# A change to a kernel

A Trainium2 kernel in Tile for eight cores. Each change is traced through the code before it is run; then its result is given, and at the end why.

## The inputs

From the reference program:

~~~python
D_MODEL = 2048
BATCH = 1
SEQ = 256
DEPTH = 1
GRID_W = 64
NA_HEADS = 16
NA_HEAD_DIM = 64
NA_WIDTH = NA_HEADS * NA_HEAD_DIM
WIN_ROWS = 8
WIN_COLS = 16
F_GROUPS = 4
F_GROUP_DIM = 256
F_WIDTH = F_GROUPS * F_GROUP_DIM
MIX_IN_WIDTH = 3 * NA_WIDTH + F_WIDTH
N_BRANCHES = 2
N_GROUPS = 4
EXPERTS_PER_GROUP = 8
N_EXPERTS = N_GROUPS * EXPERTS_PER_GROUP
TOP_K = 2
D_EXPERT = 512
EXPERT_BLOCK = 128
N_MOD = 6
EPS = 1e-6
NEG_INF = -1e30
kernel_name = 'hybrid_na_fnet_hmoe_encoder'
_drawn_inputs = setup_float32
def setup_float32(seed: int = 0) -> dict:
    key = jax.random.key(0)
    ks = jax.random.split(key, 24)
    L, D = DEPTH, D_MODEL
    return {
        'x': _normal(ks[0], (BATCH, SEQ, D), 1.0),
        'c': _normal(ks[1], (BATCH, D), 1.0),
        'norm1_g': 1.0 + _normal(ks[2], (L, D), 0.02),
        'norm2_g': 1.0 + _normal(ks[3], (L, D), 0.02),
        'ada_w': _normal(ks[4], (L, D, N_MOD * D), 0.5 * D ** -0.5),
        'ada_b': _normal(ks[5], (L, N_MOD * D), 0.02),
        'mix_in_w': _normal(ks[6], (L, D, MIX_IN_WIDTH), D ** -0.5),
        'na_rpb': _normal(ks[7], (L, NA_HEADS, 2 * WIN_ROWS - 1, 2 * WIN_COLS - 1), 0.1),
        'na_out_w': _normal(ks[8], (L, NA_WIDTH, D), NA_WIDTH ** -0.5),
        'fourier_out_w': _normal(ks[9], (L, F_WIDTH, D), F_WIDTH ** -0.5),
        'branch_gate_w': _normal(ks[10], (L, D, N_BRANCHES * D), D ** -0.5),
        'branch_gate_b': _normal(ks[11], (L, N_BRANCHES * D), 0.02),
        'mix_out_w': _normal(ks[12], (L, D, D), D ** -0.5),
        'router_group_w': _normal(ks[13], (L, D, N_GROUPS), D ** -0.5),
        'router_group_b': _normal(ks[14], (L, N_GROUPS), 0.01),
        'router_expert_w': _normal(ks[15], (L, D, N_EXPERTS), D ** -0.5),
        'router_expert_b': _normal(ks[16], (L, N_EXPERTS), 0.01),
        'expert_w_gate': _normal(ks[17], (L, N_EXPERTS, D, D_EXPERT), D ** -0.5),
        'expert_w_up': _normal(ks[18], (L, N_EXPERTS, D, D_EXPERT), D ** -0.5),
        'expert_w_down': _normal(ks[19], (L, N_EXPERTS, D_EXPERT, D), D_EXPERT ** -0.5),
        'final_g': 1.0 + _normal(ks[20], (D,), 0.02),
    }
def setup_float32(seed=0):
    import zlib
    import numpy as np
    out = dict(_drawn_inputs(seed))
    spreads = {}
    factors = {'norm1_g': 8.0,
     'norm2_g': 6.378,
     'ada_b': 3.294,
     'na_rpb': 8.0,
     'branch_gate_b': 8.0,
     'router_group_b': 8.0,
     'router_expert_b': 8.0,
     'final_g': 2.879}
    for name, (base, spread) in spreads.items():
        noise = np.random.default_rng([zlib.crc32(name.encode()), seed]).standard_normal(out[name].shape)
        drawn = base * np.exp(spread * noise) if base else spread * noise
        out[name] = jnp.asarray(drawn.astype(out[name].dtype))
    for name, factor in factors.items():
        out[name] = (out[name] * factor).astype(out[name].dtype)
    return out
def setup_inputs():
    return {k: jnp.asarray(v).astype(jnp.bfloat16) for k, v in setup_float32(0).items()}
~~~

## The kernel

This version passes the check below. Parts that the changes do not touch are left out, as marked.

~~~python
import ml_dtypes
import numpy as np
import concourse.bass as bass
from concourse.libnrt import PhysicalAddress
from concourse.replica_groups import get_dma_mask_from_physical, logical_to_physical_core_id
from concourse import mybir
C = ("core_a", "core_b", "hbm")
GROUPS = [list(range(8))]
BF, F16, F32 = mybir.dt.bfloat16, mybir.dt.float16, mybir.dt.float32
ACT = mybir.ActivationFunctionType
ALU = mybir.AluOpType
AX = mybir.AxisListType
ET = mybir.EngineType
EPS = 1e-6
D = 2048
CAP = 64
KB = 1024
def input_shard_spec():
    return {
        "na_rpb": (None, C, None, None),
        "na_out_w": (None, None, C),
        "fourier_out_w": (None, None, C),
        "mix_out_w": (None, None, C),
        "router_group_w": (None, C, None),
        "router_expert_w": (None, C, None),
        "expert_w_gate": (None, C, None, None),
        "expert_w_up": (None, C, None, None),
        "expert_w_down": (None, C, None, None),
    }
def _tables():
    col = np.arange(128) % 64
    cs = np.clip(col - 8, 0, 48)
    ok = (col[None, :64] >= cs[:, None]) & (col[None, :64] < cs[:, None] + 16)
    mask = np.where(ok, 0.0, -1e30).astype(np.float32)
    return mask[::-1].astype(ml_dtypes.bfloat16)
def kernel(tc, ins, outs):
# ... lines 37 to 40 left out
    SYNC = mybir.DependencyInfo(mybir.DependencyClass.Sync, mybir.DependencyReason.DATA)
    with (
        tc.sbuf_pool(name="big", bufs=1) as big,
        tc.sbuf_pool(name="ms", bufs=1) as ms,
        tc.tile_pool(name="dr", bufs=1, space=bass.MemoryType.DRAM) as drp,
        tc.psum_pool(name="pp", bufs=6) as pp,
        tc.psum_pool(name="pq", bufs=1) as pqp,
        tc.manual_schedule(),
    ):
        def bt(name, shape, dt, off):
            return big.tile(shape, dt, name=name, offset=off * KB)
        def mt(name, shape, dt):
            return ms.tile(shape, dt, name=name)
        npb = [0]
        def ps(shape, dt=F32):
            npb[0] += 1
            return pp.tile(shape, dt, name=f"ps{npb[0]}", tag="b")
# ... lines 58 to 76 left out
        def rsqrt_act(ss, n):
            nr[0] += 1
            y = mt(f"ry{nr[0]}", [128, n], F32)
            nc.scalar.activation(y[:], ss, ACT.Sqrt, scale=1.0 / D, bias=epc[:])
            nc.vector.reciprocal(y[:], y[:])
            return y
# ... lines 83 to 85 left out
        def wdma(o, i, depth=4, swap=False):
            n = o.shape[1] // 2
            for j, sl in enumerate((slice(0, n), slice(n, 2 * n))):
                src = i[:, bass.ds((other if j else side) * n, n)] if swap else i[:, sl]
                ins_ = nc.sync.dma_start(out=o[:, sl], in_=src)
                if len(hist) >= depth:
                    tc.add_manual_dep(ins_.ins, hist[-depth].ins.name, SYNC, reason="pace")
                hist.append(ins_)
        def kp(ap):
            return ap.rearrange("(k p) f -> p k f", p=128)
        def allgather(dst, src, pat):
            with tc.collective(replica_groups=GROUPS, shared_outs=[dst], sems=1) as cc:
                inc = cc.remote_dma_broadcast_einops(dst, src, remote_sem=cc.sems[0], repeat=pat)
                cc.wait_inc(cc.sems[0], inc, acquire=[dst])
# ... lines 100 to 117 left out
        pd = drp.tile([2, 1024], BF, name="pd")
# ... lines 119 to 127 left out
        ada = ins["ada_w"][0]
        def load256(name, src, off, swap=False):
            w = bt(name, [128, 16, 256], BF, off)
            src = kp(src)
            for hf in range(2):
                wdma(w[:, hf * 8:hf * 8 + 8, :], src[:, bass.ds((other if hf else side) * 8, 8) if swap else slice(hf * 8, hf * 8 + 8), :])
            return w
        def load_ada(name, piece, off):
            return load256(name, ada[:, bass.ds(pid * 256 + piece * D, 256)], off)
# ... lines 137 to 172 left out
        idf = mt("idf", [128, 128], F32)
        idb = mt("idb", [128, 128], BF)
        tab = mt("tab", [128, 512], F16)
        id16, rev16, tri16, one16 = (tab[:, 128 * i:128 * i + 128] for i in range(4))
        nc.vector.tensor_scalar(idb[:], t16[:, 0:128], t16[:, 128:129], None, ALU.is_equal)
        nc.vector.tensor_scalar(idf[:], t16[:, 0:128], t16[:, 128:129], None, ALU.is_equal)
        nc.vector.tensor_scalar(id16, t16[:, 0:128], t16[:, 128:129], None, ALU.is_equal)
# ... lines 180 to 194 left out
        pvb = ps([128, 48], BF)
        nc.tensor.transpose(pvb[:], vb[:], idb[0:48, 0:48])
        pva = ps([128, 128], BF)
        nc.tensor.transpose(pva[:], va[:], idb[:])
        vbt = mt("vbt", [128, 3, 16], F32)
        nc.vector.tensor_copy(vbt[:].rearrange("p a b -> p (a b)"), pvb[:])
# ... lines 201 to 207 left out
        for g in range(4):
            pt = ps([128, 4, 256], BF)
            for t in range(2):
                for a in range(4):
                    k = 4 * g + a
                    nc.tensor.transpose(pt[:, a, t * 128:t * 128 + 128], x[:, t, k * 128:k * 128 + 128], idb[:])
            xT.append(pt)
        rs = rsqrt_act(ss[:], 2)
# ... lines 216 to 239 left out
        def gemv_cols(wa, wb):
            p = ps([128, 4, 2])
            first = True
            for i, w in enumerate((wa, wb)):
                for k in range(16):
                    for j in range(2):
                        nc.tensor.matmul(p[:, i * 2 + j, :], w[:, k, j * 128:j * 128 + 128], chl[:, k, :],
                                         start=first, stop=(i == 1 and k == 15 and j == 1), skip_group_check=True)
                        first = False
            return p
        def mod_pair(p, dst, piece_sc, piece_sh, gain):
            m4 = mt(f"m4_{piece_sc}", [128, 2, 2], F32)
            nc.vector.tensor_reduce(m4[:].rearrange("p a b -> p (a b)"), p[:], AX.X, ALU.add)
            t2 = mt(f"m2_{piece_sc}", [128, 2], F32)
            nc.vector.tensor_tensor(t2[:], m4[:, 0, :], own[:, piece_sc, :], ALU.add)
            nc.vector.scalar_tensor_tensor(dst[:, 0:2], t2[:], 1.0, gain, ALU.add, ALU.mult)
            nc.vector.tensor_tensor(dst[:, 2:4], m4[:, 1, :], own[:, piece_sh, :], ALU.add)
        pg = gemv_cols(w_sc1, w_sh1)
        def scale_x(g):
            nc.vector.tensor_tensor(xr[:, bass.ds((other if g // 2 else side) * 8 + (g % 2) * 4, 4), :], xT[g][:], rsb[:].broadcast_to([128, 4, 256]), ALU.mult)
# ... lines 260 to 264 left out
        def warm(n, after=None):
            p = ps([128, 512])
            if after is not None:
                nc.tensor.matmul(p[:, 0:2], idf[:], after, start=True, stop=True)
            for i in range(n):
                nc.tensor.matmul(p[:], id16, tab[:], start=True, stop=True)
# ... lines 271 to 274 left out
        def make_h(hf):
            nc.vector.tensor_copy(modl[:, 4 * hf:4 * hf + 4, :], modall[:, bass.ds((other if hf else side) * 4, 4), :])
            for g in range(4 * hf, 4 * hf + 4):
                sl = slice(2 * g, 2 * g + 2)
                for a in range(2):
                    k = 2 * g + a
                    nc.vector.tensor_scalar(xr[:, k, :], xr[:, k, :], modl[:, g, a:a + 1], modl[:, g, 2 + a:3 + a], ALU.mult, ALU.add)
                nc.scalar.copy(hhi[:, sl, :], xr[:, sl, :])
        make_h(0)
        for g in range(4):
            sl = slice(2 * g, 2 * g + 2)
            eng = nc.vector if g >= 2 else nc.gpsimd
            eng.tensor_tensor(hlo[:, sl, :], xr[:, sl, :], hhi[:, sl, :], ALU.subtract)
        half = bass.ds((pid % 2) * 128, 128)
        for i in range(2):
# ... lines 290 to 296 left out
        block = tc.collective(replica_groups=GROUPS, shared_outs=[rqk[:], rvu[:], ag1_f], sems=3)
# ... lines 298 to 300 left out
        def proj(p, w, h, first, last):
            for k in range(8):
                for j in range(2):
                    nc.tensor.matmul(p[:, j, :], w[:, k, j * 128:j * 128 + 128], h[:, k, :], start=(first and k == 0 and j == 0),
                                     stop=(last and k == 7 and j == 1), skip_group_check=True)
        for k in range(8):
            for p, w in ((pq, wq), (pk, wk)):
                for j in range(2):
                    nc.tensor.matmul(p[:, j, :], w[:, k, j * 128:j * 128 + 128], hhi[:, k, :], start=(k == 0 and j == 0), stop=False, skip_group_check=True)
        proj(pq, wq, hlo, False, True)
        proj(pk, wk, hlo, False, True)
        sc = [ps([128, 2, 256]) for _ in range(2)]
        for h in range(2):
            for t in range(2):
                nc.tensor.matmul(sc[h][:, t, :], rev16, bm[:, h, 128 - 128 * t:384 - 128 * t], start=(t == 0), stop=False, skip_group_check=True)
        proj(pu, wu, hhi, True, True)
        for k in range(8):
            for t in range(2):
                nc.tensor.matmul(pv[:, t, :], hhi[:, k, t * 128:t * 128 + 128], wv[:, k, :], start=(k == 0 and t == 0), stop=(k == 7 and t == 1), skip_group_check=True)
        sqk = bt("sqk", [128, 2, 256], F32, 170)
        svu = bt("svu", [128, 768], F16, 174)
# ... lines 322 to 343 left out
        for t in range(2):
            for h in range(2):
                hs = slice(64 * h, 64 * h + 64)
                nc.tensor.matmul(sc[h][:, t, :], qk[hs, 0, t * 128:t * 128 + 128], qk[hs, 1, :], start=False, stop=True, skip_group_check=True)
        make_h(1)
        for h in range(2):
# ... lines 350 to 368 left out
        def gate(b, j):
            p = ps([128, 256])
            for k in range(16):
                nc.tensor.matmul(p[:], bg[b][:, k, j * 128:j * 128 + 128], hhi[:, k, :], start=(k == 0), stop=(k == 15))
            nc.scalar.activation(gt[:, b, j, :], p[:], ACT.Tanh, scale=0.5, bias=hb[:, b * 2 + j:b * 2 + j + 1])
        gate(0, 0)
        po = ps([128, 256])
        s1 = ms.tile([128, 2, 256], F16, name="s1", tag="s", bufs=2)
# ... lines 377 to 386 left out
        py = ps([128, 256])
# ... lines 388 to 394 left out
        for b, j in ((1, 0), (0, 1), (1, 1)):
            gate(b, j)
        gbc = mt("gbc", [128, 2, 256], F32)
        gbc = mt("gbc", [128, 2, 256], F32)
        grow = [None, None]
        def gemv_rows(w, i):
            p = ps([2, 256])
            for k in range(16):
                nc.tensor.matmul(p[:], chl[:, k, :], w[:, k, :], start=(k == 0), stop=(k == 15))
            grow[i] = bt(f"grow{i}", [2, 256], F32, 42 if i == 0 else 47)
            nc.vector.tensor_copy(grow[i][:], p[:])
        def gate_bcast(i, f):
            p = ps([128, 256])
            nc.tensor.matmul(p[:], onf[0:2, :], grow[i][:], start=True, stop=False)
            nc.tensor.matmul(p[:], one16[0:1, :], gb[:, i, :], start=False, stop=True)
            nc.scalar.mul(gbc[:, i, :], p[:], f)
        s2 = ms.tile([128, 2, 256], F16, name="s2", tag="s", bufs=2)
        ab = bt("ab", [128, 2, 256], F32, 40)
        for j in range(2):
            p = ps([128, 2, 256])
            for b in range(2):
                for r in range(8):
                    nc.tensor.matmul(p[:, b, :], wno[b][:, r, j * 128:j * 128 + 128], ag1[:, r, b, :], start=(r == 0), stop=(r == 7))
            nc.vector.scalar_tensor_tensor(ab[:], gt[:, :, j, :], 1.0, p[:], ALU.add, ALU.mult)
            nc.vector.tensor_tensor(s2[:, j, :], ab[:, 0, :], ab[:, 1, :], ALU.add)
        ag2 = bt("ag2", [128, 8, 2, 256], F16, 148)
        allgather(ag2[:].rearrange("p r a b -> p r (a b)"), s2[:].rearrange("p a b -> p (a b)"), "R p f -> S p R f")
        gemv_rows(w_g1, 0)
        gate_bcast(0, 0.5)
        pfr = ps([128, 292])
        nc.tensor.matmul(pfr[:], one16[0:1, :], frow[:], start=True, stop=True)
        nc.scalar.copy(frb[:], pfr[:])
        rp = mt("rp", [128, 79], F32)
        nc.vector.memset(rp[:, 78:79], 0.0)
        mod_pair(gemv_cols(w_sc2, w_sh2), rp[:, 74:78], 4, 3, own2[:, 1, :])
        x1 = mt("x1", [128, 2, 256], F32)
        px = ps([128, 2, 256])
        for t in range(2):
            for k in range(16):
                r, j = divmod(k, 2)
                nc.tensor.matmul(px[:, t, :], ag2[:, r, j, t * 128:t * 128 + 128], wout[:, k, :], start=(k == 0), stop=(k == 15))
        wrf = mt("wrf", [128, 2, 36], F32)
        nc.vector.tensor_copy(wrf[:], wr[:])
        pc0 = ps([36, 1])
        for j in range(2):
            nc.tensor.matmul(pc0[:], wrf[:, j, :], rp[:, 76 + j:77 + j], start=(j == 0), stop=(j == 1))
        nc.vector.tensor_copy(rp[0:36, 78:79], pc0[:])
        nc.vector.tensor_tensor(x1[:], px[:], gbc[:, 0:1, :].broadcast_to([128, 2, 256]), ALU.mult)
        nc.vector.tensor_tensor(x1[:], x1[:], xs[:], ALU.add)
        s3 = ms.tile([128, 512], F16, name="s3", tag="s", bufs=2)
        nc.vector.tensor_copy(s3[:], x1[:].rearrange("p t f -> p (t f)"))
        junk = bt("junk", [128, 256], F32, 47)
        for t in range(2):
            nc.scalar.activation(junk[:], x1[:, t, :], ACT.Square, accum_out=rp[:, 72 + t:73 + t])
        xaT = bt("xaT", [128, 2, 256], F32, 44)
        pt = ps([128, 2, 256])
        for j in range(2):
            for t in range(2):
                nc.tensor.transpose(pt[:, j, t * 128:t * 128 + 128], x1[:, t, j * 128:j * 128 + 128], idf[:])
            nc.vector.tensor_scalar(xaT[:, j, :], pt[:, j, :], rp[:, 74 + j:75 + j], None, ALU.mult)
        pl = ps([128, 2, 36])
        for t in range(2):
            for j in range(2):
                nc.tensor.matmul(pl[:, t, :], xaT[:, j, t * 128:t * 128 + 128], wrf[:, j, :], start=(j == 0), stop=(j == 1))
        nc.vector.tensor_copy(rp[:, 0:72], pl[:].rearrange("p t f -> p (t f)"))
        agx = bt("agx", [128, 8, 2, 256], F16, 156)
        agr = bt("agr", [128, 8, 79], F32, 164)
        agx_f = agx[:].rearrange("p r a b -> p r (a b)")
        with tc.collective(replica_groups=GROUPS, shared_outs=[agx_f, agr[:]], sems=2) as cc:
            i1 = cc.remote_dma_broadcast_einops(agx_f, s3[:], remote_sem=cc.sems[0], repeat="R p f -> S p R f")
            i2 = cc.remote_dma_broadcast_einops(agr[:], rp[:], remote_sem=cc.sems[1], repeat="R p f -> S p R f")
            cc.wait_inc(cc.sems[1], i2, acquire=[agr[:]])
            cc.wait_inc(cc.sems[0], i1, acquire=[agx_f])
        once = [168, 172, 176, 180]
        ring = list(range(0, 140, 4))
        ring = ring[:10] + ring[12:]
        nch = [0]
        def chunk(shape, src):
            i = nch[0]
            nch[0] += 1
            w = bt(f"ch{i}", shape, BF, once[i] if i < 4 else ring[(i - 4) % len(ring)])
            wdma(w[:], src)
            return w
        chunks = []
        for e in range(4):
            wg, wu_ = kp(ins["expert_w_gate"][0, e]), kp(ins["expert_w_up"][0, e])
            wd = ins["expert_w_down"][0, e].rearrange("(k p) f -> p k f", p=128)
            gu = []
            for kc in range(4):
                sl = slice(kc * 4, kc * 4 + 4)
                gu.append((chunk([128, 4, 512], wg[:, sl, :]), chunk([128, 4, 512], wu_[:, sl, :])))
            chunks.append((gu, [chunk([128, D], wd[:, f, :]) for f in range(4)]))
        S = mt("S", [128, 75], F32)
        nc.vector.tensor_reduce(S[:, 72:74], agr[:, :, 72:74].rearrange("p r f -> p f r"), AX.X, ALU.add)
        nc.vector.tensor_reduce(S[:, 74:75], agr[:, :, 78:79].rearrange("p r f -> p f r"), AX.X, ALU.add)
        scol = mt("scol", [36, 128], F32)
        nc.scalar.copy(scol[:], S[0:36, 74:75].broadcast_to([36, 128]))
        pcst = ps([128, 36])
        nc.tensor.matmul(pcst[:], scol[:], idf[0:36, 0:36], start=True, stop=True)
        nc.vector.tensor_reduce(S[:, 0:72], agr[:, :, 0:72].rearrange("p r f -> p f r"), AX.X, ALU.add)
        r2 = rsqrt(S[:, 72:74], 2)
        cst = mt("cst", [128, 36], F32)
        nc.vector.tensor_tensor(cst[:], pcst[:], rb, ALU.add)
        lg = mt("lg", [128, 2, 36], F32)
        for t in range(2):
            nc.vector.scalar_tensor_tensor(lg[:, t, :], S[:, t * 36:t * 36 + 36], r2[:, t:t + 1], cst[:], ALU.mult, ALU.add)
        gm = mt("gm", [128, 2], F32)
        nc.vector.tensor_reduce(gm[:], lg[:, :, 0:4], AX.X, ALU.max)
        def bc(ap, n):
            return ap.unsqueeze(2).broadcast_to([128, 2, n])
        oh = mt("oh", [128, 2, 4], F32)
        nc.vector.tensor_tensor(oh[:], lg[:, :, 0:4], bc(gm[:], 4), ALU.is_equal)
        ge = mt("ge", [128, 2, 4], F32)
        nc.vector.tensor_tensor(ge[:], lg[:, :, 0:4], bc(gm[:], 4), ALU.subtract)
        nc.scalar.activation(ge[:], ge[:], ACT.Exp)
        gz = mt("gz", [128, 2], F32)
        nc.vector.tensor_reduce(gz[:], ge[:], AX.X, ALU.add)
        nc.vector.tensor_scalar(oh[:], oh[:], -1.0, 1e30, ALU.add, ALU.mult)
        sel = mt("sel", [128, 2, 32], F32)
        for t in range(2):
            nc.vector.tensor_tensor(sel[:, t, :].rearrange("p (g e) -> p g e", g=4), lg[:, t, 4:36].rearrange("p (g e) -> p g e", g=4),
                                    oh[:, t, :].unsqueeze(2).broadcast_to([128, 4, 8]), ALU.add)
        m1 = mt("m1", [128, 2], F32)
        m2 = mt("m2", [128, 2], F32)
        o1 = mt("o1", [128, 2, 32], F32)
        o2 = mt("o2", [128, 2, 32], F32)
        nc.vector.tensor_reduce(m1[:], sel[:], AX.X, ALU.max)
        nc.vector.tensor_tensor(o1[:], sel[:], bc(m1[:], 32), ALU.is_equal)
        nc.vector.scalar_tensor_tensor(sel[:], o1[:], -1e30, sel[:], ALU.mult, ALU.add)
        nc.vector.tensor_reduce(m2[:], sel[:], AX.X, ALU.max)
        nc.vector.tensor_tensor(o2[:], sel[:], bc(m2[:], 32), ALU.is_equal)
        w2 = mt("w2", [128, 2], F32)
        w1 = mt("w1", [128, 2], F32)
        nc.vector.tensor_tensor(w2[:], m2[:], m1[:], ALU.subtract)
        nc.scalar.activation(w2[:], w2[:], ACT.Exp)
        nc.vector.scalar_tensor_tensor(w1[:], w2[:], 1.0, gz[:], ALU.add, ALU.mult)
        nc.vector.reciprocal(w1[:], w1[:])
        nc.vector.tensor_tensor(w2[:], w2[:], w1[:], ALU.mult)
        warm(10, gm[:])
        a2s = mt("a2s", [128, 8, 4], F32)
        nc.gpsimd.tensor_copy(a2s[:], agr[:, :, 74:78])
        mine = bass.ds(pid * 4, 4)
        s32 = mt("s32", [128, 2, 32], F32)
        nc.vector.tensor_tensor(s32[:], o1[:], o2[:], ALU.add)
        s32h = mt("s32h", [128, 2, 32], F16)
        nc.vector.tensor_copy(s32h[:], s32[:])
        pos = ps([128, 2, 32])
        nc.tensor.matmul(pos[:, 0, :], tri16, s32h[:, 0, :], start=True, stop=True)
        nc.tensor.matmul(pos[:, 1, :], one16, s32h[:, 0, :], start=True, stop=False)
        nc.tensor.matmul(pos[:, 1, :], tri16, s32h[:, 1, :], start=False, stop=True)
        pcnt = ps([1, 32])
        for t in range(2):
            nc.tensor.matmul(pcnt[:], one16[:, 0:1], s32h[:, t, :], start=(t == 0), stop=(t == 1))
        poss = mt("poss", [128, 2, 4], F32)
        nc.vector.tensor_copy(poss[:], pos[:, :, mine])
        sr = mt("sr", [128, 2, 4], F32)
        nc.vector.tensor_tensor(sr[:], s32[:, :, mine], bc(r2[:], 4), ALU.mult)
        G = bt("G", [128, 2, 4, CAP], F16, 148)
        for t in range(2):
            for e in range(4):
                nc.vector.tensor_scalar(G[:, t, e, :], iota, poss[:, t, e:e + 1], sr[:, t, e:e + 1], ALU.is_equal, ALU.mult)
        pc = mt("pc", [128, 2, 2, 32], F16)
        nc.vector.tensor_copy(pc[:, 0], pos[:])
        c2 = mt("c2", [128, 2, 32], F32)
        nc.gpsimd.tensor_tensor(c2[:], o1[:], bc(w1[:], 32), ALU.mult)
        c3 = mt("c3", [128, 2, 32], F32)
        nc.gpsimd.tensor_tensor(c3[:], o2[:], bc(w2[:], 32), ALU.mult)
        nc.gpsimd.tensor_tensor(pc[:, 1], c2[:], c3[:], ALU.add)
        xg = bt("xg", [128, 16, 4 * CAP], BF, 140)
        for g in range(8):
            p = ps([128, 2, 4 * CAP])
            for a in range(2):
                for t in range(2):
                    nc.tensor.matmul(p[:, a, :], agx[:, g, t, a * 128:a * 128 + 128], G[:, t].rearrange("p e s -> p (e s)"), start=(t == 0), stop=(t == 1))
            for a in range(2):
                if a:
                    nc.scalar.activation(xg[:, 2 * g + a, :], p[:, a, :], ACT.Identity, scale=agr[:, g, 74 + a:75 + a], bias=agr[:, g, 76 + a:77 + a])
                else:
                    nc.vector.tensor_scalar(xg[:, 2 * g + a, :], p[:, a, :], agr[:, g, 74 + a:75 + a], agr[:, g, 76 + a:77 + a], ALU.mult, ALU.add)
        most = mt("most", [1, 1], mybir.dt.int32)
        nc.vector.tensor_reduce(most[:], pcnt[:], AX.X, ALU.max)
        pcT = bt("pcT", [128, 2, 256], F16, 164)
        nc.vector.memset(pcT[:], 0.0)
        pt = ps([32, 2, 256], F16)
        for i in range(2):
            for t in range(2):
                nc.tensor.transpose(pt[:, i, t * 128:t * 128 + 128], pc[:, i, t, :], id16)
        nc.vector.tensor_copy(pcT[0:32], pt[:])
        E = bt("E", [128, 32, 64], F16, 152)
        nc.gpsimd.tensor_copy(E[:], id16[:, 0:32].unsqueeze(2).broadcast_to([128, 32, 64]))
        CmT = bt("CmT", [128, 16, 256], F16, 176)
        def build_combine(pr):
            for r in range(8):
                e0 = 4 * r + 2 * pr
                p = ps([128, 2, 256])
                nc.tensor.matmul(p[:].rearrange("p a b -> p (a b)"), E[:, e0:e0 + 2, :].rearrange("p a b -> p (a b)"),
                                 pcT[:].rearrange("p a b -> p (a b)"), start=True, stop=True)
                pw = bt(f"pw{e0}", [128, 256], F32, 165 + r % 2)
                nc.scalar.copy(pw[:], p[:, 1, :])
                nc.vector.scalar_tensor_tensor(CmT[:, 2 * r + pr, :], p[:, 0, :], ioc, pw[:], ALU.is_equal, ALU.mult)
        recv = [bt(f"recv{i}", [128, 8, 256], BF, 168 + 4 * i) for i in range(2)]
        moe = pqp.tile([128, 2, 512], F32, name="moe")
        zer = mt("zer", [128, 256], BF)
        nc.gpsimd.memset(zer[:], 0.0)
        for h in range(2):
            nc.tensor.matmul(moe[:, h, 0:256], idb[:], zer[:], start=True, stop=True)
        def exchange(lo, hi, pr):
            dst = recv[pr][lo:hi]
            with tc.collective(replica_groups=GROUPS, shared_outs=[dst], sems=1) as cc:
                inc = cc.remote_dma_broadcast_einops(dst, Y[pr][lo:hi, :].rearrange("p (s f) -> p s f", s=8), remote_sem=cc.sems[0], rearrange="R p S f -> S p R f")
                cc.wait_inc(cc.sems[0], inc, acquire=[dst])
        Y = []
        def beyond_capacity():
            cwm = mt("cwm", [128, 2, 4], F32)
            banks = [ps([128, 2, 256]) for _ in range(4)]
            nc.vector.scalar_tensor_tensor(cwm[:], poss[:], float(CAP), pc[:, 1, :, mine], ALU.is_ge, ALU.mult)
            dgr = bt("dgr", [128, 2, 128], F16, 46)
            for t in range(2):
                nc.vector.tensor_scalar(dgr[:, t, :], idf[:], r2[:, t:t + 1], None, ALU.mult)
            xt = bt("xt", [128, 16, 256], BF, 52)
            for g in range(8):
                p = banks[g % 4]
                for a in range(2):
                    for t in range(2):
                        nc.tensor.matmul(p[:, a, t * 128:t * 128 + 128], agx[:, g, t, a * 128:a * 128 + 128], dgr[:, t, :], start=True, stop=True)
                for a in range(2):
                    nc.vector.tensor_scalar(xt[:, 2 * g + a, :], p[:, a, :], a2s[:, g, a:a + 1], a2s[:, g, 2 + a:3 + a], ALU.mult, ALU.add)
            acc = bt("acc", [128, 2, D], F32, 60)
            nc.vector.memset(acc[:], 0.0)
            nw = [0]
            def wload(shape, src):
                w = bt(f"ov{nw[0]}", shape, BF, 76 + 4 * (nw[0] % 3))
                nw[0] += 1
                nc.gpsimd.dma_start(out=w[:], in_=src)
                return w
            for e in range(4):
                srcs = [kp(ins["expert_w_gate"][0, e]), kp(ins["expert_w_up"][0, e])]
                oth = bt(f"oth{e}", [128, 2, 256], F32, 40)
                oac = bt(f"oac{e}", [128, 4, 256], BF, 44)
                for i in range(2):
                    for kc in range(4):
                        for gi in range(2):
                            w = wload([128, 4, 256], srcs[gi][:, kc * 4:kc * 4 + 4, i * 256:i * 256 + 256])
                            for kk in range(4):
                                for f in range(2):
                                    nc.tensor.matmul(banks[gi][:, f, :], w[:, kk, f * 128:f * 128 + 128], xt[:, kc * 4 + kk, :],
                                                     start=(kc == 0 and kk == 0 and f == 0), stop=(kc == 3 and kk == 3), skip_group_check=True)
                    nc.scalar.activation(oth[:], banks[0][:], ACT.Tanh, scale=0.5)
                    nc.vector.scalar_tensor_tensor(oth[:], oth[:], 1.0, banks[0][:], ALU.add, ALU.mult)
                    nc.vector.scalar_tensor_tensor(oac[:, 2 * i:2 * i + 2, :], oth[:], 0.5, banks[1][:], ALU.mult, ALU.mult)
                wdsrc = kp(ins["expert_w_down"][0, e])
                for c in range(4):
                    w = wload([128, 4, 512], wdsrc[:, :, c * 512:c * 512 + 512])
                    for t in range(2):
                        p = banks[2 + t][:].rearrange("p a b -> p (a b)")
                        for f in range(4):
                            nc.tensor.matmul(p, oac[:, f, t * 128:t * 128 + 128], w[:, f, :], start=(f == 0), stop=(f == 3))
                        a = acc[:, t, c * 512:c * 512 + 512]
                        nc.vector.scalar_tensor_tensor(a, p, cwm[:, t, e:e + 1], a, ALU.mult, ALU.add)
            snd = bt("snd", [128, 8, 2, 256], BF, 52)
            for t in range(2):
                nc.vector.tensor_copy(snd[:, :, t, :], acc[:, t, :].rearrange("p (s f) -> p s f", s=8))
            rcv = bt("rcv", [128, 8, 512], BF, 76)
            with tc.collective(replica_groups=GROUPS, shared_outs=[rcv[:]], sems=1) as cc:
                inc = cc.remote_dma_broadcast_einops(rcv[:], snd[:].rearrange("p s a b -> p s (a b)"), remote_sem=cc.sems[0], rearrange="R p S f -> S p R f")
                cc.wait_inc(cc.sems[0], inc, acquire=[rcv[:]])
            for t in range(2):
                for r in range(8):
                    for h in range(2):
                        nc.tensor.matmul(moe[:, h, t * 128:t * 128 + 128], idb[:], rcv[:, r, t * 256 + h * 128:t * 256 + h * 128 + 128], start=False, stop=False, skip_group_check=True)
        def combine(lo, hi, pr):
            for t in range(2):
                for r in range(8):
                    for h in range(2):
                        nc.tensor.matmul(moe[:, h, t * 128:t * 128 + 128], CmT[lo:hi, 2 * r + pr, t * 128:t * 128 + 128], recv[pr][lo:hi, r, h * 128:h * 128 + 128],
                                         start=False, stop=False, skip_group_check=True)
        dup = bt("dup", [64, 8, 256], F16, 164)
        for e in range(4):
            gu, wd = chunks[e]
            p = ps([128, 8, CAP])
            for kc in range(4):
                for gi in range(2):
                    w = gu[kc][gi]
                    for kk in range(4):
                        for f in range(4):
                            nc.tensor.matmul(p[:, gi * 4 + f, :], w[:, kk, f * 128:f * 128 + 128], xg[:, kc * 4 + kk, e * CAP:(e + 1) * CAP],
                                             start=(kc == 0 and gi == 0 and kk == 0 and f == 0), stop=(kc == 3 and gi == 1 and kk == 3 and f == 3), skip_group_check=True)
            th = ms.tile([128, 4, CAP], F32, name=f"th{e}", tag="th", bufs=2)
            act = ms.tile([128, 4, CAP], BF, name=f"act{e}", tag="act", bufs=2)
            nc.scalar.activation(th[:], p[:, 0:4, :], ACT.Tanh, scale=0.5)
            nc.vector.scalar_tensor_tensor(th[:], th[:], 1.0, p[:, 0:4, :], ALU.add, ALU.mult)
            nc.vector.scalar_tensor_tensor(act[:], th[:], 0.5, p[:, 4:8, :], ALU.mult, ALU.mult)
            if e == 2:
                w_g2 = bt("w_g2", [128, 16, 256], BF, 52)
                g2src = kp(ada[:, bass.ds(pid * 256 + 5 * D, 256)])
                for hf in range(2):
                    wdma(w_g2[:, hf * 8:hf * 8 + 8, :], g2src[:, hf * 8:hf * 8 + 8, :])
                combine(0, 128, 0)
            if e == 3:
                combine(0, 64, 1)
            if e < 2:
                build_combine(e)
            lo = 64 * (e % 2)
            if e == 2:
                nc.vector.tensor_copy(dup[:], CmT[64:128].rearrange("p (r i) t -> p r i t", i=2)[:, :, 1, :])
            if e % 2 == 0:
                Y.append(bt(f"Y{e // 2}", [128, D], BF, 148 + 2 * e))
            py = [ps([128, 512]) for _ in range(2)]
            for f in range(4):
                for c in range(2):
                    for h in range(2):
                        cc = 2 * h + c
                        w = wd[f][:, cc * 512:cc * 512 + 512]
                        if e == 3:
                            w = wd[f][:, c * 1024:c * 1024 + 1024].rearrange("p (s h f) -> p s h f", s=4, h=2)[:, :, h, :]
                        nc.tensor.matmul(py[c][64 * h:64 * h + 64, :], act[:, f, :], w, start=(f == 0), stop=(f == 3))
            if e == 0:
                cnt = nc.values_load(most[0:1, 0:1], min_val=0, max_val=256)
            if e == 1:
                with tc.If(cnt > CAP):
                    beyond_capacity()
            if e == 3:
                yc = bt("yc", [128, 8, 128], BF, 148)
                nc.vector.tensor_copy(yc[:, 0:4, :], py[0][:].rearrange("p (s f) -> p s f", s=4))
                nc.scalar.copy(yc[:, 4:8, :], py[1][:].rearrange("p (s f) -> p s f", s=4))
                rc = bt("rc", [128, 8, 128], BF, 168)
                with tc.collective(replica_groups=GROUPS, shared_outs=[rc[:]], sems=1) as cc:
                    inc = cc.remote_dma_broadcast_einops(rc[:], yc[:], remote_sem=cc.sems[0], rearrange="R p S f -> S p R f")
                    cc.wait_inc(cc.sems[0], inc, acquire=[rc[:]])
                continue
            for c in range(2):
                for h in range(2):
                    cc = 2 * h + c
                    dst = Y[e // 2][lo:lo + 64, cc * 512:cc * 512 + 512]
                    if c:
                        nc.scalar.copy(dst, py[c][64 * h:64 * h + 64, :])
                    else:
                        nc.vector.tensor_copy(dst, py[c][64 * h:64 * h + 64, :])
            if e:
                exchange(*((0, 128, 0), (0, 64, 1))[e - 1])
        fa = [bt(f"fa{t}", [128, 8, 129], F32, 140 + 5 * t) for t in range(2)]
        for t in range(2):
            nc.gpsimd.memset(fa[t][:], 0.0)
        nc.scalar.activation(dum[:], epc[:], ACT.Sqrt)
        pg2 = ps([128, 256])
        nc.tensor.matmul(pg2[:], one16[0:1, :], gb[:, 1, :], start=True, stop=False)
        for k in range(16):
            nc.tensor.matmul(pg2[:], chl[:, k, 0:1].broadcast_to([128, 128]), w_g2[:, k, :], start=False, stop=(k == 15))
        nc.scalar.copy(gbc[:, 1, :], pg2[:])
        for t in range(2):
            for i in range(8):
                for h in range(2):
                    c = dup[:, i, t * 128:t * 128 + 128] if h == 0 else CmT[64:128, 2 * i + 1, t * 128:t * 128 + 128]
                    nc.tensor.matmul(moe[:, h, t * 128:t * 128 + 128], c, rc[64 * h:64 * h + 64, i, :],
                                     start=False, stop=(i == 7), skip_group_check=True)
        junk2 = bt("junk2", [128, 256], F32, 158)
        x2 = bt("x2", [128, 2, 256], F32, 156)
        fs = [mt(f"fs{t}", [128, 129], F32) for t in range(2)]
        for t in range(2):
            for h in range(2):
                sl = slice(128 * h, 128 * h + 128)
                nc.vector.tensor_tensor(x2[:, t, sl], moe[:, h, t * 128:t * 128 + 128], gbc[:, 1, sl], ALU.mult)
            nc.vector.tensor_tensor(x2[:, t, :], x2[:, t, :], x1[:, t, :], ALU.add)
            nc.scalar.activation(junk2[:], x2[:, t, :], ACT.Square, accum_out=fs[t][:, 128:129])
            nc.vector.tensor_tensor(fs[t][:, 0:128].bitcast(BF), x2[:, t, :], fgb, ALU.mult)
        with tc.collective(replica_groups=GROUPS, shared_outs=[fa[0][:], fa[1][:]], sems=2) as cc:
            for arm in tc.SwitchCoreId([ET.Pool]):
                rank = arm.logical % 8
                phys = [logical_to_physical_core_id(arm.logical - rank + r, arm.node_id_4, trn_type="TRN2") for r in range(8)]
                masks = [get_dma_mask_from_physical(ph, phys[0]) for ph in phys]
                to = PhysicalAddress.from_phys(phys[0])
                for t in range(2):
                    cc.remote_dma(fa[t][:, rank, :], fs[t][:], remote_sem=cc.sems[t], pid=to.pnc, routing_id=to.rid, dma_engine_mask=masks[rank])
                if rank == 0:
                    for t in range(2):
                        cc.wait_inc(cc.sems[t], sum(m.bit_count() for m in masks), acquire=[fa[t][:]])
        ot = bt("ot", [128, 2, 8, 256], BF, 160)
        for t in range(2):
            sf = mt(f"sf{t}", [128, 1], F32)
            nc.vector.tensor_reduce(sf[:], fa[t][:, :, 128:129].rearrange("p r t -> p t r"), AX.X, ALU.add)
            sf = rsqrt_act(sf[:], 1)
            for hf in range(2):
                sl = slice(4 * hf, 4 * hf + 4)
                nc.vector.tensor_scalar(ot[:, t, sl], fa[t][:].bitcast(BF)[:, sl, 0:256], sf[:], None, ALU.mult)
                nc.sync.dma_start(out=out[0, t * 128:t * 128 + 128, hf * 1024:hf * 1024 + 1024], in_=ot[:, t, sl].rearrange("p r f -> p (r f)"))
~~~

## The check

Each version is built for the chip and then run in the instruction-level simulator with its race detector on. The run must end, and the outputs must be finite and agree with the reference within bounds. A version can fail by a data race, a semaphore race, a deadlock, NaN or inf, wrong values, a read of memory that it has not written, or a refusal by the build. The simulator fills memory that was never written with NaN and refuses most reads of bytes that still belong to an earlier tile. Tile gives a tile its slot at its first write; tiles of one tag take their slots in the order in which the code first writes them, while other ready work may be reordered; a deadlock over slots is found when the kernel is built.

## Change 1, to the kernel above

~~~diff
--- before.py
+++ after.py
@@ -593,11 +593,12 @@
                 nc.scalar.copy(pw[:], p[:, 1, :])
                 nc.vector.scalar_tensor_tensor(CmT[:, 2 * r + pr, :], p[:, 0, :], ioc, pw[:], ALU.is_equal, ALU.mult)
         recv = [bt(f"recv{i}", [128, 8, 256], BF, 168 + 4 * i) for i in range(2)]
-        moe = pqp.tile([128, 2, 512], F32, name="moe")
+        moe = [[pqp.tile([128, 128], F32, name=f"moe{h}")[:] for h in range(2)], [ps([128, 128])[:] for h in range(2)]]
         zer = mt("zer", [128, 256], BF)
         nc.gpsimd.memset(zer[:], 0.0)
-        for h in range(2):
-            nc.tensor.matmul(moe[:, h, 0:256], idb[:], zer[:], start=True, stop=True)
+        for t in range(2):
+            for h in range(2):
+                nc.tensor.matmul(moe[t][h], idb[:], zer[:, 0:128], start=True, stop=True)
         def exchange(lo, hi, pr):
             dst = recv[pr][lo:hi]
             with tc.collective(replica_groups=GROUPS, shared_outs=[dst], sems=1) as cc:
@@ -661,12 +662,12 @@
             for t in range(2):
                 for r in range(8):
                     for h in range(2):
-                        nc.tensor.matmul(moe[:, h, t * 128:t * 128 + 128], idb[:], rcv[:, r, t * 256 + h * 128:t * 256 + h * 128 + 128], start=False, stop=False, skip_group_check=True)
+                        nc.tensor.matmul(moe[t][h], idb[:], rcv[:, r, t * 256 + h * 128:t * 256 + h * 128 + 128], start=False, stop=False, skip_group_check=True)
         def combine(lo, hi, pr):
             for t in range(2):
                 for r in range(8):
                     for h in range(2):
-                        nc.tensor.matmul(moe[:, h, t * 128:t * 128 + 128], CmT[lo:hi, 2 * r + pr, t * 128:t * 128 + 128], recv[pr][lo:hi, r, h * 128:h * 128 + 128],
+                        nc.tensor.matmul(moe[t][h], CmT[lo:hi, 2 * r + pr, t * 128:t * 128 + 128], recv[pr][lo:hi, r, h * 128:h * 128 + 128],
                                          start=False, stop=False, skip_group_check=True)
         dup = bt("dup", [64, 8, 256], F16, 164)
         for e in range(4):
@@ -745,7 +746,7 @@
             for i in range(8):
                 for h in range(2):
                     c = dup[:, i, t * 128:t * 128 + 128] if h == 0 else CmT[64:128, 2 * i + 1, t * 128:t * 128 + 128]
-                    nc.tensor.matmul(moe[:, h, t * 128:t * 128 + 128], c, rc[64 * h:64 * h + 64, i, :],
+                    nc.tensor.matmul(moe[t][h], c, rc[64 * h:64 * h + 64, i, :],
                                      start=False, stop=(i == 7), skip_group_check=True)
         junk2 = bt("junk2", [128, 256], F32, 158)
         x2 = bt("x2", [128, 2, 256], F32, 156)
@@ -753,7 +754,7 @@
         for t in range(2):
             for h in range(2):
                 sl = slice(128 * h, 128 * h + 128)
-                nc.vector.tensor_tensor(x2[:, t, sl], moe[:, h, t * 128:t * 128 + 128], gbc[:, 1, sl], ALU.mult)
+                nc.vector.tensor_tensor(x2[:, t, sl], moe[t][h], gbc[:, 1, sl], ALU.mult)
             nc.vector.tensor_tensor(x2[:, t, :], x2[:, t, :], x1[:, t, :], ALU.add)
             nc.scalar.activation(junk2[:], x2[:, t, :], ACT.Square, accum_out=fs[t][:, 128:129])
             nc.vector.tensor_tensor(fs[t][:, 0:128].bitcast(BF), x2[:, t, :], fgb, ALU.mult)
~~~

### Trace

1. The diff, hunk by hunk.
 - Hunk 1: `moe` was one `pqp` tile `[128, 2, 512]` F32. It becomes a 2×2 list of APs. `moe[0][h]` comes from `pqp` under names moe0 and moe1, `[128, 128]` F32 each. `moe[1][h]` comes from `ps`, so from pool `pp`, tag "b", bufs=6. The zeroing matmuls become four, with `zer[:, 0:128]`.
 - Hunk 2: `beyond_capacity` accumulates into `moe[t][h]`.
 - Hunk 2 again: `combine` does the same.
 - Hunk 3: the last accumulation, from `rc`, does the same.
 - Hunk 4: the final read for `x2` takes `moe[t][h]`.

2. Shapes and operands. The old destination `moe[:, h, t * 128:t * 128 + 128]` was `[128, 128]`, and the new AP is `[128, 128]`. The zeroing matmul has stationary `idb` 128×128 and moving `zer[:, 0:128]`, giving 128×128. The read in hunk 4 has one PSUM operand (`moe[t][h]`) and one SBUF operand (`gbc`), as before; VectorE may take one tensor input from PSUM. All legal.

3. PSUM total. Pool `pp` has 6 slots of one bank each. The old `moe` was 2·512·4 = 4096 bytes per partition, two banks, so 6 + 2 = 8. A `[128, 128]` F32 tile is 512 bytes, padded to one 2 KiB bank. `mt` passes only `name` to a bufs=1 pool and all its tiles live side by side, so distinct names are distinct tags. moe0 and moe1 therefore take one bank each: 2 + 6 = 8. The total stays at the 16 KiB per partition.

4. Does zeroing leave the accumulate bits right? The Trainium skill's PSUM page says a `first_mm` matmul clears the bits of its whole bank in the quadrants it writes, and then sets them on its own columns. Each of the four APs now sits in its own bank, since two live tiles never share one. Four `start=True` matmuls thus clear four separate banks, each sets columns 0 to 127, and every later matmul has `start=False` on exactly those columns. The sums are kept. In the old form, one 256-column start per bank did the same job.

5. Lifetimes of the two new "b" tiles. First write: the zeroing matmuls, before the expert loop. Last read: `nc.vector.tensor_tensor(x2[:, t, sl], moe[t][h], ...)` for t = 1, after the expert loop. So two of the six "b" slots are held across the whole loop. Four are left for everything else in that span.

6. Demand of the ordinary path in the loop, with four slots to serve it.
 - e = 0: `p = ps([128, 8, CAP])` is 8·64·4 = 2048 bytes, one bank. Its last reader is the `act` op. `build_combine(0)` takes eight tiles one after another, each read by `nc.scalar.copy` and `scalar_tensor_tensor`, which come right behind its matmul. `py` then takes two. The `py` copies follow in the same trip. Peak need is at most `p`, one or two combine tiles and two `py`; each is freed by readers that precede the next need in the code. Four serve.
 - e = 2: `combine(0, 128, 0)` allocates nothing; `p` and two `py`. Fits.
 - e = 3: `p`, two `py` read by the `yc` copies, then `pg2`. Fits.

7. Trip e = 1 contains the branch. Order in the code:
 - `p`, then the `th` and `act` ops, which finish with `p`.
 - `build_combine(1)`, eight tiles released in turn.
 - `py = [ps([128, 512]) for _ in range(2)]` and the 16 matmuls that write both `py` tiles.
 - `with tc.If(cnt > CAP): beyond_capacity()`.
 - only then `for c in range(2): for h in range(2):` with `nc.scalar.copy(dst, py[c]...)` and `nc.vector.tensor_copy(dst, py[c]...)`.
 So on entering the If both `py` tiles are written and not yet read.

8. What does `beyond_capacity` need? `banks = [ps([128, 2, 256]) for _ in range(4)]`, each 2·256·4 = 2048 bytes, one slot. First writes: `p = banks[g % 4]`, so g = 0 writes banks[0], g = 1 banks[1], g = 2 banks[2], g = 3 banks[3]. Are any freed before the others are taken? banks[0] and banks[1] return at g = 4 and 5 and serve as `banks[gi]` for all four experts; banks[2] and banks[3] return at g = 6 and 7 and serve as `banks[2 + t]`. All four overlap.

9. Count before the change: two `py` plus four `banks` = 6, exactly bufs=6. `moe` was in `pqp` and cost none. That fits with nothing spare.
 Count after the change: two `moe[1]` + two `py` + four `banks` = 8 against 6. On entry 4 are held; banks[0] (g = 0) takes the fifth, banks[1] (g = 1) the sixth, and banks[2] at g = 2 finds none.

10. Can any holder release before banks[2] is written?
 - `py` release needs the copies after the If. The code is under `tc.manual_schedule()`, and a conditional block is scheduled as one discrete unit, with outside instructions not interleaved. The copies sit on ACT and DVE behind the block.
 - banks[0] and banks[1] release needs expert code that follows g = 2 inside the same block.
 - `moe[1]` release needs the `x2` reads after the loop.
 Every release comes after the write that wants the slot. This is a cycle.

11. Does the cycle depend on `cnt`? The branch is taken only at run time, but slots for tiles inside it are assigned when the kernel is built, and a deadlock over slots is found there. So the rarity of more than 64 tokens per expert does not hide it. If "b" slots are handed out strictly in turn instead of from a free pool, the sixth later "b" tile after a `moe[1]` tile would meet the held slot even sooner, with the same kind of failure.

12. Remaining places, briefly. `rsqrt` is partly left out; the change does not touch it. The `combine` and `rc` accumulations name the right t and h. `dup`, `rc` and `CmT` are untouched. No semaphore changes. The numbers would come out as before if the kernel could be built.

13. Weighing. Shapes, bank total and accumulate bits all close. The one fault is slot demand: eight tiles of tag "b" live at once inside `beyond_capacity` against six slots, with every release behind the blocked write. It does not depend on data, and it is met at build time, before any value is computed. The forecast is a slot deadlock.

Verdict before the run: it deadlocks (chance of passing: 4 in 100).

### Result

The version deadlocked.

~~~text
concourse.bass_interp.DeadlockException: Deadlock detected!
Tile ps73_3707 (needed by I-3705, BassTileConditionalBlock from kernel.py::715) is waiting for a slot of tag 'b' of pool 'pp' (bufs=6); only 4 of that tag's slots are held (by ps49_3293, ps50_3294, ps71_3687, ps72_3688), but this control-flow block can't start until as many are free as its body uses.
If the tiles on a line above must be live at the same time, raise bufs= for their tag or give some of them another tag.
Core 0, ins I-4670, InstTensorCopy from kernel.py::733 deadlocked waiting for instruction I-3705, BassTileConditionalBlock from kernel.py::715 to start in instruction I-4670
Core 0, ins I-4671, InstTensorCopy from kernel.py::733 deadlocked waiting for instruction I-4670, InstTensorCopy from kernel.py::733 to start in instruction I-4671
Core 0, ins I-4672, InstTensorCopy from kernel.py::731 deadlocked waiting for instruction I-3705, BassTileConditionalBlock from kernel.py::715 to start in instruction I-4672
Core 0, ins I-4673, InstTensorCopy from kernel.py::731 deadlocked waiting for instruction I-4672, InstTensorCopy from kernel.py::731 to start in instruction I-4673
Core 0, ins I-4674, InstRemoteDMABroadcastHostgenTriggerAnt from kernel.py::604 deadlocked waiting for instruction I-4637, InstRemoteWaitInc from kernel.py::661 to start in instruction I-4674
Core 0, ins I-4674, InstRemoteDMABroadcastHostgenTriggerAnt from kernel.py::604 deadlocked waiting for instruction I-3705, BassTileConditionalBlock from kernel.py::715 to start in instruction I-4674
Core 0, ins I-4674, InstRemoteDMABroadcastHostgenTriggerAnt from kernel.py::604 deadlocked waiting for instruction I-4634, InstRemoteDMABroadcastHostgenTriggerAnt from kernel.py::659 to start in instruction I-4674
Core 0, ins I-4675, InstRegisterAlu from kernel.py::604 deadlocked waiting for instruction I-4635, InstRegisterAlu from kernel.py::659 to start in instruction I-4675
[cut]
~~~

## Trying a fix

Steps 9 and 10 found this. The message's four holders are the `moe[1]` pair (ps49, ps50) and both `py` (ps71, ps72); ps73 is likely `banks[0]`, refused already at block entry. Two slots remain, so `beyond_capacity` must work with two `banks`.

~~~diff
--- before.py
+++ after.py
@@ -608,5 +608,5 @@
         def beyond_capacity():
             cwm = mt("cwm", [128, 2, 4], F32)
-            banks = [ps([128, 2, 256]) for _ in range(4)]
+            banks = [ps([128, 2, 256]) for _ in range(2)]
             nc.vector.scalar_tensor_tensor(cwm[:], poss[:], float(CAP), pc[:, 1, :, mine], ALU.is_ge, ALU.mult)
             dgr = bt("dgr", [128, 2, 128], F16, 46)
@@ -615,5 +615,5 @@
             xt = bt("xt", [128, 16, 256], BF, 52)
             for g in range(8):
-                p = banks[g % 4]
+                p = banks[g % 2]
                 for a in range(2):
                     for t in range(2):
@@ -648,5 +648,5 @@
                     w = wload([128, 4, 512], wdsrc[:, :, c * 512:c * 512 + 512])
                     for t in range(2):
-                        p = banks[2 + t][:].rearrange("p a b -> p (a b)")
+                        p = banks[t][:].rearrange("p a b -> p (a b)")
                         for f in range(4):
                             nc.tensor.matmul(p, oac[:, f, t * 128:t * 128 + 128], w[:, f, :], start=(f == 0), stop=(f == 3))
~~~

Two `moe[1]`, two `py` and two `banks` make exactly six, so the block can start. The down products reuse the gate and up banks only after the `oac` reads, and each begins with `start=True`; Tile orders these reuses. PSUM stays at eight banks, and the four `moe` banks remain separate. The risk is a second shortage elsewhere with four slots free, which step 6 makes unlikely. Chance of passing: 90 in 100.

The patched version passed the check.

The pass confirms that the block can start with two `banks`, and that the values stay within bounds; the patched version was not run on a chip. Nothing printed shows that any core took the branch, so the pass alone does not test the values that the patched body computes. The patch cures the fault for the check. All four separate `moe` banks stay. It gives up the four-bank rotation over `g` and the separate down-product banks, so the products of `g` wait for the reads of `g - 2`, and the next expert's gate and up products wait for the reads of the down products. The `f` = 2 and 3 matmuls of the down products had to follow the gate and up reads already, through `oac`. The count of six leaves no spare slot.

## Why change 1 failed

The deciding rule comes from the message: a control-flow block "can't start until as many are free as its body uses". The body's slots count as one demand at its start, and the copies that would release `py` stand behind the block. Before the change the accumulators lay in `pqp`, outside the shared tag, so the body's demand just fitted beside `py`.

On a chip. The build stops while the instructions are being ordered, so no program exists and nothing reaches a chip.

The trace in hindsight. The forecast was right. Step 9 decided it with "two `moe[1]` + two `py` + four `banks` = 8 against 6", after step 7 had found the two `py` tiles unread.

Step 9 is false in where it stops: "banks[2] at g = 2 finds none". The body never begins, so no bank in it is taken. Step 10, which asks what can release "before banks[2] is written" and lists `banks[0]` and `banks[1]` among the holders, and the "blocked write" of step 13 are the same slip: what waits is the block's start.

Step 11 left open whether slots are "handed out strictly in turn". The result settles it: later tiles of the tag got slots while the `moe[1]` pair stayed held. It also bears out that the body's slots count at build time, whatever `cnt` would be at run time.

To carry over. When a long-lived PSUM tile moves into a shared tag, add it to the tiles still live before each conditional block and to all the further slots that the block's body takes. The body's slots have to be free before the block starts, apart from those that its tiles already hold, as the `moe[1]` pair does here.
